# A change to a kernel

A Trainium2 kernel in raw Bass. Each change is traced through the code before it is run; then its result is given, and at the end why.

## The inputs

From the reference program:

~~~python
D_MODEL = 1024
BATCH = 1
SEQ = 256
DEPTH = 2
HY_WIDTH = 768
HY_EMB = 33
HY_FFN = 64
HY_FAST_DECAY_PCT = 0.3
HY_SLOW_DECAY_PCT = 1.5
HY_TARGET = 1e-2
HEAD_DIM = 64
ATT_GROUPS = ((128, 1), (512, 4), (2048, 16))
HEADS_PER_GROUP = 4
N_HEADS = HEADS_PER_GROUP * len(ATT_GROUPS)
ATT_WIDTH = N_HEADS * HEAD_DIM
ATT_OUT = HEADS_PER_GROUP * HEAD_DIM
ROPE_THETA = 10000.0
N_BRANCHES = 2
IN_SPLITS = (3 * HY_WIDTH, ATT_WIDTH, ATT_WIDTH, ATT_WIDTH, D_MODEL, D_MODEL)
IN_COLS = sum(IN_SPLITS)
N_EXPERTS = 16
N_GROUPS = 4
EXPERTS_PER_GROUP = N_EXPERTS // N_GROUPS
TOP_K = 2
D_EXPERT = 512
NORM_EPS = 1e-6
MASK_VALUE = -1e30
kernel_name = "hybrid_hyena_dilated_attn_grouped_moe_encoder"
_drawn_inputs = setup_inputs
def setup_inputs(seed: int = 0) -> dict:
    key = jax.random.key(seed)
    ks = iter(jax.random.split(key, 32))
    def nrm(shape, scale):
        return jax.random.normal(next(ks), shape, jnp.float32) * scale
    D, E, F = D_MODEL, N_EXPERTS, D_EXPERT
    C3 = 3 * HY_WIDTH
    return {
        "x": nrm((BATCH, SEQ, D), 1.0),
        "c": nrm((BATCH, D), 1.0),
        "norm1_g": 1.0 + nrm((DEPTH, D), 0.02),
        "norm2_g": 1.0 + nrm((DEPTH, D), 0.02),
        "w_ada": nrm((DEPTH, D, 6 * D), D ** -0.5),
        "b_ada": nrm((DEPTH, 6 * D), 0.02),
        "w_in": nrm((DEPTH, D, IN_COLS), D ** -0.5),
        "w_sc": nrm((DEPTH, 3, C3), 3 ** -0.5),
        "b_sc": nrm((DEPTH, C3), 0.02),
        "hf_w1": nrm((DEPTH, HY_EMB, HY_FFN), HY_EMB ** -0.5),
        "hf_b1": nrm((DEPTH, HY_FFN), 0.1),
        "hf_w2": nrm((DEPTH, HY_FFN, HY_FFN), HY_FFN ** -0.5),
        "hf_b2": nrm((DEPTH, HY_FFN), 0.1),
        "hf_w3": nrm((DEPTH, HY_FFN, HY_FFN), HY_FFN ** -0.5),
        "hf_b3": nrm((DEPTH, HY_FFN), 0.1),
        "hf_w4": nrm((DEPTH, HY_FFN, 2 * HY_WIDTH), 0.01),
        "hf_freq": 1.0 + nrm((DEPTH, HY_FFN), 0.01),
        "hy_bias": nrm((DEPTH, HY_WIDTH), 0.5),
        "w_br_h": nrm((DEPTH, HY_WIDTH, D), HY_WIDTH ** -0.5),
        "w_br_a": nrm((DEPTH, ATT_OUT, D), ATT_OUT ** -0.5),
        "w_out": nrm((DEPTH, D, D), D ** -0.5),
        "router_w": nrm((D, E), D ** -0.5),
        "router_bias": nrm((E,), 0.01),
        "moe_w1": nrm((DEPTH, E, D, F), D ** -0.5),
        "moe_w3": nrm((DEPTH, E, D, F), D ** -0.5),
        "moe_w2": nrm((DEPTH, E, F, D), F ** -0.5),
        "final_g": 1.0 + nrm((D,), 0.02),
    }
def setup_inputs(seed=0):
    import zlib
    import numpy as np
    out = dict(_drawn_inputs(seed))
    spreads = {}
    factors = {'hf_freq': 8.0, 'final_g': 2.796}
    for name, (base, spread) in spreads.items():
        noise = np.random.default_rng([zlib.crc32(name.encode()), seed]).standard_normal(out[name].shape)
        drawn = base * np.exp(spread * noise) if base else spread * noise
        out[name] = __import__('jax').numpy.asarray(drawn.astype(out[name].dtype))
    for name, factor in factors.items():
        out[name] = (out[name] * factor).astype(out[name].dtype)
    return out
~~~

## The kernel

This version passes the check below. Parts that the changes do not touch are left out, as marked.

~~~python
from collections import deque
from contextlib import ExitStack
import numpy as np
import concourse.bass as bass
from concourse import mybir
F32 = mybir.dt.float32
I32 = mybir.dt.int32
ALU = mybir.AluOpType
ACT = mybir.ActivationFunctionType
AX = mybir.AxisListType
P = 128
D = 1024
# ... lines 13 to 16 left out
HY = 768
NH_CH = HY // P
# ... lines 19 to 23 left out
GROUPS = 3
HPG = 4
# ... lines 26 to 32 left out
UNITS = NT * HPG
# ... lines 34 to 47 left out
RANKS = [()] * len(FIXED) + [tuple(r for r, _ in step) for step in PLAN]
TILES = [(0, 0, 1, 1)] * len(FIXED) + [tuple(e for e, (_, n) in enumerate(step) for _ in range(n)) for step in PLAN]
MOE = [(s, m, e) for s in range(STEPS) for m in range(3) for e in range(max(TILES[s]) + 1)]
TURNS = 2
W = 512
# ... lines 53 to 57 left out
IN_A = 9
# ... lines 59 to 63 left out
SEVEN = 6
HW = W // 2
# ... lines 66 to 169 left out
def trunk_kernel(nc, t, out):
    with ExitStack() as ctx:
# ... lines 172 to 182 left out
        wide = sb("wide", [P, LATE + 2 * SEQ + 2 * HW2 + TAPS + ND * 32 + (DEPTH + 2) * FFN])
# ... lines 184 to 232 left out
        prob = hy[:, 0:UNITS * KEYS].rearrange("p (u n) -> p u n", u=UNITS)
# ... lines 234 to 251 left out
        acc_start = [region(W) for _ in range(2)]
# ... lines 253 to 261 left out
        ct = [region(HW2) for _ in range(4)]
# ... lines 263 to 272 left out
        keep1, keep5 = [area[:, AREA - 4 * W + b * HW:AREA - 4 * W + (b + 1) * HW] for b in range(2)]
        both16, both15 = mtmp[:, 0:HW], mtmp[:, HW:W]
        def chunks(a, n):
            return a.rearrange("p (k n) -> p k n", n=n)
        half_h, half_d = NH_CH // 2, ND // 2
        sums_x = [chunks(hy[:, at:at + half_h * P], P)
                  for at in (4 * HY, 4 * HY + half_h * P, 5 * HY + NH_CH * SEQ, 5 * HY + NH_CH * SEQ + half_h * P)]
        sums_h = [chunks(hy[:, 12 * W:13 * W], P), chunks(hy[:, 13 * W:14 * W], P),
                  chunks(area[:, AREA - W:AREA], P), chunks(hy[:, 10 * W:11 * W], P)]
        mixed_h = [chunks(hy[:, b * HY:(b + 1) * HY], HW) for b in range(3)]
        mixed_d = [chunks(area[:, mtmp_end:mtmp_end + 2 * W], HW) for mtmp_end in (2 * D + W, 2 * D + 3 * W)]\
            + [chunks(hy[:, 8 * W:10 * W], HW)]
        sums_m = [chunks(area[:, 2 * D + (1 + b) * W:2 * D + (2 + b) * W], P) for b in range(4)]
        mixed_m = [chunks(hT[:, 4 * b:4 * b + 4, :].rearrange("p k n -> p (k n)"), HW) for b in range(2)]\
            + [chunks(hy[:, 12 * W:14 * W], HW)]
# ... lines 288 to 290 left out
        selg = [region(NT * P).rearrange("p (t s) -> p t s", t=NT) for _ in range(2)]
# ... lines 292 to 298 left out
        rt = [region(NT * NE) for _ in range(13)]
# ... lines 300 to 307 left out
        small = [region(NE) for _ in range(3)]
# ... lines 309 to 314 left out
        square, placed, fitted = [region(NE * NE).rearrange("p (a b) -> p a b", a=NE) for _ in range(3)]
# ... lines 316 to 319 left out
        better = [region(NT * NG * EPG * EPG).rearrange("p (a e f) -> p a e f", a=NT * NG, e=EPG) for _ in range(3)]
        ahead_g = [region(NT * NG * NG).rearrange("p (t g h) -> p t g h", t=NT, g=NG) for _ in range(3)]
        gscore, grank, chosen = [region(NT * NG).rearrange("p (t g) -> p t g", t=NT) for _ in range(3)]
# ... lines 323 to 327 left out
        def hw4(l, b, n):
            rows = slice(l * FFN, (l + 1) * FFN)
# ... lines 330 to 407 left out
        p_pt = sem("p_pt")
        a_pt = sem("a_pt")
# ... lines 410 to 417 left out
        p_gate = sem("p_gate")
        a_gate = sem("a_gate")
        p_br = sem("p_br")
        p_sev = sem("p_sev")
# ... lines 422 to 424 left out
        v_mix = sem("v_mix")
# ... lines 426 to 461 left out
        def spill_sems(tag):
            return {n: sem(f"{n}_{tag}") for n in (
# ... lines 464 to 466 left out
        def head(L):
# ... lines 468 to 472 left out
            yield from (("in", 8), ("in", IN_A), ("ada", N_LATE), ("ada", N_LATE + 1), ("in", IN_A + 1))
            for b in range(2):
                if L + 1 < DEPTH:
                    yield "next", b
                yield "brh", b
            for b in range(2):
                if L + 1 < DEPTH:
                    yield "next", 2 + b
                yield "in", IN_A + 2 + b
            yield from (("bra", 0), ("out", 0), ("out", 1))
        loads = []
        for L in range(DEPTH):
# ... lines 485 to 488 left out
        def place_blocks():
            landings = [0] * len(halves)
            free = [(u, None) for u in range(EXTRA)]
            for key in loads:
                L, kind, b, half = key
                if kind == "moe":
                    if (b, half) == ((0, 0, 0), 0):
                        ringed = [f for f in free if f[0] < EXTRA]
                        free = [(u, None) for u in (TABLE, EXTRA, EXTRA + 1)]\
                            + ringed[:RING] + [(EXTRA + 2, None)] + ringed[RING:] + [(EXTRA + 3, None)]
                        if L + 1 == DEPTH:
                            free.insert(12, (ROWS, None))
                    if (b, half) == ((0, 1, 0), 0):
                        free.append((TAIL, None))
                    u, old = free.pop(0)
                    while (L, u) in LAST and b[0] > LAST[L, u]:
                        u, old = free.pop(0)
                    plan[key] = halves[u], u, landings[u] + 16, [old]
                    free.append((u, key))
                else:
                    at = {u: i for i, (u, _) in enumerate(free)}
                    r = min((r for r in range(RING) if 2 * r in at and 2 * r + 1 in at),
                            key=lambda r: max(at[2 * r], at[2 * r + 1]))
                    olds = [free[at[2 * r + h]][1] for h in range(2)]
                    free = [f for f in free if f[0] // 2 != r]
                    u = 2 * r
                    plan[key] = ring[r], u, landings[u] + 16, olds[:1] if olds[0] == olds[1] else olds
                    free += [(u, key), (u + 1, key)]
                landings[u] += 16
        place_blocks()
        def slot(L, kind, b, half=None):
            space, u, value, _ = plan[L, kind, b, half]
            return space, slot_in[u], value
        def released(L, kind, b, half):
            if kind == "ada":
                return (p_ada, b + 1) if L == 0 and b < N_EARLY else (v_ada, L * N_ADA + b + 1)
            if kind == "next":
                return v_ada, (L + 1) * N_ADA + b + 1
            if kind == "in":
                if b < 4:
                    return p_u, L * NSC + 4 * b + 4
                if b < 7:
                    return p_qk, L * 6 + 2 * b - 7
                if b < IN_A:
                    return p_v, L * 3 + (1, 3)[b - 7]
                q = b - IN_A
                return (p_gate, L * 4 + 2 * q + 2) if q < 2 else (p_sev, (L * SEVEN + q) * 7 + 6)
            if kind == "brh":
                return p_sev, (L * SEVEN + b) * 7 + 6
            if kind == "bra":
                return p_br, L * 4 + 4
            if kind == "out":
                return p_sev, (L * SEVEN + 4 + b) * 7 + 7 - b
            s, m, _ = b
            if half == 0:
                return p_half, (L * STEPS + s) * 3 + m + 1
            return (p_up, (L * STEPS + s) * 2 + 1 + m) if m < 2 else (p_down, (L * STEPS + s + 1) * 2)
        def first_add(L, i):
            return L * 18 + (4 * i if i < 4 else 12 + i)
        def acc(L, n):
            if N_EARLY <= n < N_LATE:
                return acc_main[n % 2]
            return (acc_next if L or n >= N_LATE else acc_start)[n % 2]
        def rate_bank(l, n):
            return filter_bank(l, n) if l else bank[1 + n]
        def spectra_after(L, c):
            u = 2 * (c - FILTER_C)
            return range(u, u + 2) if L == 0 and c >= FILTER_C and u < 8 else ()
        def taps_after(L, c):
            return range(4 + 2 * c, 6 + 2 * c) if L == 0 and c < 2 else ()
        def nyquist_after(L, c):
            return L == 0 and c == FILTER_C + 4
        def taps_in(L, s, spot):
            return range(4 * spot, 4 * spot + 4) if L + 1 < DEPTH and s == TAPS_STEP else ()
        def spectra_in(L, s, spot):
            return range(4 * spot, 4 * spot + 4) if L + 1 < DEPTH and s == SPECTRA_STEP else ()
        def nyquist_in(L, s):
            return L + 1 < DEPTH and s == SPECTRA_STEP + 1
        def filter_bank(L, n):
            return bank[(5, 4 if L else 7)[n]]
        s_settled = sem("s_settled")
        v_ss = sem("v_ss")
        v_rs = sem("v_rs")
        a_xn1 = sem("a_xn1")
        def settle(eng):
            eng.sem_inc(s_settled, 1)
        block = ctx.enter_context(nc.Block())
        @block.sync
        def _(sp):
            sp.dma_start(zpos[0:EMB, :], t["zpos"]).then_inc(s_mlp, 16)
            sp.dma_start(hw1[:, :, :], t["hf_w1"].rearrange("l k n -> k l n")).then_inc(s_mlp, 16)
            for n, name in ((0, "hf_b1"), (3, "hf_freq")):
                sp.dma_start(hrow[n:n + 1, :], t[name].rearrange("(a l) n -> a (l n)", a=1)).then_inc(s_mlp, 16)
            for n in range(2):
                sp.dma_start(rates[32 * n:32 * n + 1, :], t["decay"][n:n + 1, :]).then_inc(s_rates, 16)
            for L, kind, b, half in loads:
                _, u, _, olds = plan[L, kind, b, half]
                dst, landing, _ = slot(L, kind, b, half)
                for old in olds:
                    if old:
                        done, value = released(*old)
                        sp.wait_ge(done, value)
                    elif u == TABLE:
                        sp.wait_ge(p_sev, L * SEVEN * 7 + 1)
                    elif u == ROWS:
                        sp.wait_ge(p_br, L * 4 + 4)
                    elif u == TAIL:
                        sp.wait_ge(v_sel, L * STEPS + 2)
                    elif u == EXTRA + 3:
                        sp.wait_ge(v_wo, (L + 1) * 8)
                    elif u == EXTRA + 2:
                        sp.wait_ge(p_sev, (L * SEVEN + 4) * 7)
                    elif u >= EXTRA:
                        sp.wait_ge(p_sev, (L * SEVEN + 2) * 7)
                if kind == "bra":
                    sp.dma_start(dst[:, 0:2 * D].rearrange("p (k f) -> p k f", f=D),
                                 t["w_br_a"][L, :, :].rearrange("(k p) f -> p k f", p=P)).then_inc(landing, 16)
                elif kind == "brh":
                    sp.dma_start(dst[:, 0:NH_CH * W].rearrange("p (k f) -> p k f", f=W),
                                 t["w_br_h"][L, :, b * W:(b + 1) * W].rearrange("(k p) f -> p k f", p=P))\
                      .then_inc(landing, 16)
                elif kind == "moe":
# ... lines 611 to 617 left out
                    elif s < len(FIXED):
                        experts = FIXED[s]
                    name, order = ("moe_w1", "moe_w3", "moe_w2")[m], "(p k) f -> p k f"
                    part = slice(half * (NF if m == 2 else ND) // 2, (half + 1) * (NF if m == 2 else ND) // 2)
                    sp.dma_start(dst.rearrange("p (k f) -> p k f", f=D if m == 2 else FE),
                                 t[name][L, experts[e], :, :].rearrange(order, p=P)[:, part, :]).then_inc(landing, 16)
                else:
                    l = L + (kind == "next")
                    src = {"ada": t["w_ada"], "next": t["w_ada"], "in": t["w_in"], "out": t["w_out"]}[kind]
                    sp.dma_start(dst[:, :].rearrange("p (k f) -> p k f", f=W),
                                 src[l, :, b * W:(b + 1) * W].rearrange("(k p) f -> p k f", p=P)).then_inc(landing, 16)
            sp.wait_ge(a_chain, DEPTH * 4 + 2)
            sp.dma_start(out[0, 0:P, 0:W], xn[:, 0, 0:W]).then_inc(s_out, 16)
            sp.wait_ge(v_fin, 3)
            sp.dma_start(out[0, P:2 * P, 0:W], xn[:, 1, 0:W]).then_inc(s_out, 16)
            sp.wait_ge(s_out, 64)
        @block.gpsimd
        def _(pool):
            pool.dma_start(hw2[:, :], t["hf_w2"].rearrange("l k n -> (l k) n")).then_inc(s_mlp23, 16)
            pool.dma_start(hw3[:, :], t["hf_w3"].rearrange("l k n -> (l k) n")).then_inc(s_mlp23, 16)
            pool.dma_start(taps0[0:FFN, :], t["hf_w4"][0, :, :]).then_inc(s_taps, 16)
            pool.dma_start(brow[:, :], t["b_ada"].rearrange("l (k p) -> (l k) p", p=P)).then_inc(s_small, 16)
            for L in range(DEPTH):
                vrow = vrows[L]
                pool.dma_start(vrow[R_N1:R_WSC, :], t["norm1_g"][L, :].rearrange("(k p) -> k p", p=P)).then_inc(s_small, 16)
                pool.dma_start(vrow[R_WSC:R_BSC, :], t["w_sc"][L, :, :].rearrange("j (k p) -> (j k) p", p=P))\
                    .then_inc(s_small, 16)
                pool.dma_start(vrow[R_BSC:R_HYB, :], t["b_sc"][L, :].rearrange("(k p) -> k p", p=P)).then_inc(s_small, 16)
                pool.dma_start(vrow[R_HYB:R_ALL, :], t["hy_bias"][L, :].rearrange("(k p) -> k p", p=P)).then_inc(s_small, 16)
                pool.dma_start(b2[:, L, :, :], t["b_ada"][L, 3 * D:5 * D].rearrange("(a p k) -> p a k", a=2, p=P))\
                    .then_inc(s_small, 16)
            pool.dma_start(n2[:, :, :], t["norm2_g"].rearrange("l (p k) -> p l k", p=P)).then_inc(s_small, 16)
            for L in range(DEPTH):
                if L == 0:
                    _, landing, value = slot(0, "in", 0)
                    pool.wait_ge(landing, value)
                    pool.dma_start(cst[:, C_IC:C_ALL], t["cst"][:, C_IC:C_ALL]).then_inc(s_rest, 16)
                    pool.dma_start(router[:, :, :], t["router_w"].rearrange("(p k) e -> p k e", p=P)).then_inc(s_rest, 16)
                    pool.dma_start(rbias[:, :], t["router_bias"].rearrange("(a n) -> a n", a=1).to_broadcast([P, NE]))\
                        .then_inc(s_rest, 16)
                else:
                    pool.wait_ge(v_layer, L + 1)
                    settle(pool)
                    pool.dma_start(cst[:, C_IC:C_IC + 4 * W], t["cst"][:, C_IC:C_IC + 4 * W]).then_inc(s_rest, 16)
                for n, g in ((2, g1b), (5, g2b)):
                    pool.dma_start(g[:, :], t["b_ada"][L, n * D:(n + 1) * D].rearrange("(a n) -> a n", a=1)
                                   .to_broadcast([P, D])).then_inc(s_gbias, 16)
                pool.wait_ge(v_sh, 2 * L + 1)
                settle(pool)
                for j in range(4):
# ... lines 668 to 673 stand in the diff
                    for b in range(2):
                        for n in range(2):
                            src = t["hf_w4"][1, :, b * HY + n * HW2:b * HY + (n + 1) * HW2]
                            if (b, n) == (1, 1):
                                src = src.rearrange("k (a f) -> k a f", f=P)
                            pool.dma_start(hw4(1, b, n), src).then_inc(s_taps, 16)
            pool.wait_ge(p_up, DEPTH * STEPS * 2)
            settle(pool)
            pool.dma_start(fing, t["final_g"].rearrange("(a n) -> a n", a=1).to_broadcast([P, D])).then_inc(s_fing, 16)
            pool.wait_ge(s_out, 64)
        @block.tensor
        def _(pe):
            def mm(dst, lhsT, rhs, start, stop):
                return pe.matmul(dst, lhsT, rhs, start=start, stop=stop, skip_group_check=True)
            def keep_clock(b, n):
                for _ in range(n):
                    mm(bank[b][:, 0:2 * P], ident, cst[:, C_ID:C_ID + 2 * P], True, True)
            def keep_clock_short(b, n):
                for _ in range(n):
                    mm(bank[b][:, 0:P], ident, ident, True, True)
            for L in range(DEPTH):
                def landed(kind, b):
                    w, landing, value = slot(L, kind, b)
                    pe.wait_ge(landing, value)
                    return w
                def block_of(kind, b):
                    return landed(kind, b)[:, :].rearrange("p (k f) -> p k f", f=W)
                def ada_post(n, l=L):
                    pe.wait_ge(v_ada, l * N_ADA + n + 1)
                    part = acc(l, n)
                    if n // 2 in (2, 5):
                        q = (n // 2 == 5) * 2 + n % 2
                        if q >= 1:
                            pe.wait_ge(v_mod, l * 4 + q)
                        elif l == 0:
                            pe.wait_ge(a_ks, 8)
                        mm(bank[7 if n < N_LATE else 1][:, :], ones, part, True, True).then_inc(p_mod, 1)
                    elif n // 2 in (3, 4):
# ... lines 712 to 743 left out
                def taps(u, l):
# ... lines 745 to 752 left out
                    dst = filter_bank(l, n)[:, 0:HW2]
                    if (l, b, n) == (1, 1, 1):
                        dst = dst.rearrange("p (a f) -> p a f", f=P)
                    mm(dst, fh[l * FFN:(l + 1) * FFN, first:first + P], hw4(l, b, n), True, True).then_inc(p_kt, 1)
# ... lines 757 to 765 left out
                if L == 0:
# ... lines 767 to 775 left out
                    for s, w in ((1, hw2), (2, hw3)):
                        pe.wait_ge(a_fh, s)
                        settle(pe)
                        for l in range(DEPTH):
                            rows = slice(l * FFN, (l + 1) * FFN)
# ... lines 781 to 864 left out
                def conv_back(c):
# ... lines 866 to 869 left out
                    part = slice(c * P, (c + 1) * P)
# ... lines 871 to 913 left out
                def scores(tt):
                    if tt:
                        pe.wait_ge(v_s, L * NT + tt)
                    for xx in range(2):
                        for hh in range(HPG):
                            rows = slice(hh * HALF, (hh + 1) * HALF)
                            mm(bank[hh][:, 0:SEQ], qr[rows, 0, xx, tt * P:(tt + 1) * P], kr[rows, 0, xx, :],
                               xx == 0, xx == 1)
                    for c in range(2):
                        part = slice((2 * tt + c) * CLASS, (2 * tt + c + 1) * CLASS)
                        for g in (1, 2):
                            for xx in range(2):
                                for hh in range(HPG):
                                    rows = slice(hh * HALF, (hh + 1) * HALF)
# ... lines 928 to 931 left out
                def turn_prob(u):
                    pe.wait_ge(v_p, L * UNITS + u + 1)
                    if u:
                        pe.wait_ge(a_pt, L * UNITS + u)
                    for b in range(KEYS // P):
                        last = pe.transpose(bank[5][:, b * P:(b + 1) * P], prob[:, u, b * P:(b + 1) * P], ident)
                    last.then_inc(p_pt, 1)
                def values(u):
                    tt, hh = u // HPG, u % HPG
                    pe.wait_ge(a_pt, L * UNITS + u + 1)
                    rows, cols = slice(hh % 2 * HD, hh % 2 * HD + HD), slice(hh * HD, (hh + 1) * HD)
# ... lines 943 to 949 left out
                def gate(q, tt, half):
                    w = block_of("in", IN_A + q)
# ... lines 952 to 956 left out
                    if half:
                        last.then_inc(p_gate, 1)
# ... lines 959 to 966 left out
                for u in range(UNITS):
# ... lines 968 to 986 left out
                def seven(i, w, src, sums, mixed, kc):
                    n = L * SEVEN + i
                    X, Y, V = (bank[b][:, 0:HW] for b in ((2, 3, 7) if i < 4 else ((3, 1, 2), (0, 3, 1))[i - 4]))
                    added = first_add(L, i)
                    sum0 = L * 12 + i // 2 * 4
                    def product(dst, left, right, start, between=None):
                        for k in range(kc):
                            if between and k == kc - 1:
                                between(0)
                            last = mm(dst, left(k), right(k), start and k == 0, k == kc - 1)
                        last.then_inc(p_sev, 1)
                    def of(h, tt):
                        return lambda k: src[:, h * kc + k, tt * P:(tt + 1) * P]
                    def whole(h, c):
                        return lambda k: w[:, h * kc + k, c * HW:(c + 1) * HW]
                    def summed(j):
                        return lambda k: sums[j][:, k, :]
                    def combined(j):
                        return lambda k: mixed[j][:, k, :]
# ... lines 1006 to 1017 left out
                    pe.wait_ge(v_mix, n * 4 + 1)
# ... lines 1019 to 1021 left out
                    elif i < 4:
                        pe.wait_ge(v_sev, added)
                    elif i == 5:
                        pe.wait_ge(v_wo, L * 8 + 3)
                    pe.wait_ge(v_sum, sum0 + 2)
                    pe.wait_ge(v_mix, n * 4 + 2)
# ... lines 1028 to 1031 left out
                    pe.wait_ge(v_mix, n * 4 + 3)
# ... lines 1033 to 1037 left out
                    pe.wait_ge(v_mix, n * 4 + 4)
# ... lines 1039 to 1050 left out
                for q in range(2):
                    wv = landed("brh", q)[:, 0:NH_CH * W].rearrange("p (k f) -> p k f", f=W)
                    seven(q, wv, x0T, sums_x, mixed_h, half_h)
                    if L + 1 < DEPTH and q == 0:
                        ada_post(1, L + 1)
                for q in (2, 3):
                    seven(q, block_of("in", IN_A + q), hT, sums_h, mixed_d, half_d)
# ... lines 1058 to 1085 left out
                for n in range(2):
                    seven(4 + n, block_of("out", n), mT, sums_m, mixed_m, half_d)
# ... lines 1088 to 1112 left out
                def up(s, which):
                    n = L * STEPS + s
                    for k in range(ND):
                        if k % (ND // 2) == 0:
                            ws = []
                            for e in range(max(TILES[s]) + 1):
                                w, landing, value = slot(L, "moe", (s, which, e), k // (ND // 2))
                                pe.wait_ge(landing, value)
# ... lines 1121 to 1140 left out
                def down(s):
                    n = L * STEPS + s
                    pe.wait_ge(a_actT, n + 1)
                    for part in range(2):
                        ws = []
                        for e in range(max(TILES[s]) + 1):
                            w, landing, value = slot(L, "moe", (s, 2, e), part)
                            pe.wait_ge(landing, value)
# ... lines 1149 to 1255 left out
        def _(sc):
# ... lines 1257 to 1265 left out
            for L in range(DEPTH):
# ... lines 1267 to 1300 left out
                for c in range(NSC):
# ... lines 1302 to 1304 left out
                    dst = x0T[:, c, :] if c < NH_CH else zvT[:, c - NH_CH, :] if c < 2 * NH_CH else tmp[:, 0:SEQ]
                    sc.activation(dst, bank[c % 4][:, 0:SEQ], ACT.Identity,
# ... lines 1307 to 1321 left out
                def keep_values(n, dst, src):
                    sc.wait_ge(p_v, L * 3 + n + 1)
                    sc.activation(dst.rearrange("p a n -> p (a n)"), src[:, :], ACT.Copy).then_inc(a_v, 1)
                def keep_products(i):
                    n = L * SEVEN + i
# ... lines 1327 to 1332 left out
                    for j, (kept, b) in enumerate(zip((keep1, keep5), ((2, 3), (3, 1), (0, 3))[max(0, i - 3)])):
                        sc.wait_ge(p_sev, n * 7 + j + 1)
                        sc.activation(kept, bank[b][:, 0:HW], ACT.Copy).then_inc(a_sev, 1)
                def open_quarters(i):
                    n = L * SEVEN + i
                    sc.wait_ge(p_sev, n * 7 + 4)
                    sc.activation(sg[:, i % 2, 0, 0:HW], bank[2][:, 0:HW], ACT.Sigmoid).then_inc(a_gate, 1)
                    for j, (src, tt, c) in enumerate(((both15, 1, 1), (both16, 0, 1), (keep1, 1, 0))):
                        sc.wait_ge(v_sev, first_add(L, i) + 2 + j)
                        sc.activation(sg[:, i % 2, tt, c * HW:(c + 1) * HW], src, ACT.Sigmoid).then_inc(a_gate, 1)
                def open_gate(q, tt):
                    sc.wait_ge(p_gate, L * 4 + 2 * q + tt + 1)
# ... lines 1345 to 1351 left out
                for u in range(UNITS):
                    sc.wait_ge(p_pt, L * UNITS + u + 1)
                    if u:
                        sc.wait_ge(p_o, L * UNITS + u)
# ... lines 1356 to 1358 left out
                sc.wait_ge(p_o, (L + 1) * UNITS)
# ... lines 1360 to 1372 left out
                def square_part(n, j):
                    tt, c = ((0, 0), (1, 1), (0, 1), (1, 0))[j]
                    cols = slice((2 * n + c) * HW, (2 * n + c + 1) * HW)
# ... lines 1376 to 1493 left out
        def _(dv):
# ... lines 1495 to 1508 left out
            for L in range(DEPTH):
# ... lines 1510 to 1515 left out
                def ada_part(n, k, l=L, kind="ada"):
                    w, landing, value = slot(L, kind, n)
                    part, c = acc(l, n), cpad[:, k, 0:1]
                    wk = w[:, k * W:(k + 1) * W]
                    if k == 0:
                        dv.wait_ge(landing, value)
                        if n >= 2 or kind == "next":
                            dv.wait_ge(p_mod, l * N_ADA + n - 1)
                        link(dv.tensor_scalar(part, wk, c, None, ALU.mult))
                    elif k < ND - 1:
# ... lines 1526 to 1531 left out
                def ada_gate(n):
                    if n // 2 in (2, 5):
                        g = g1b if n // 2 == 2 else g2b
                        cols = slice((n % 2) * W, (n % 2 + 1) * W)
# ... lines 1536 to 1557 left out
                def angle(s):
# ... lines 1559 to 1563 left out
                    link(dv.tensor_scalar(fk, fk, MAGIC, None, ALU.subtract))
# ... lines 1565 to 1567 left out
                def shift_and_scale(l):
                    dv.wait_ge(p_mod, l * N_ADA + N_EARLY)
                    cols = slice(0, 2 * ND)
# ... lines 1571 to 1624 left out
                for c in range(NSC):
                    dv.wait_ge(a_u, L * NSC + c + 1)
                    dst = x0T[:, c, :] if c < NH_CH else zvT[:, c - NH_CH, :] if c < 2 * NH_CH else tmp[:, 0:SEQ]
                    src = bank[c % 4]
                    link(dv.scalar_tensor_tensor(dst[:, 1:SEQ], src[:, 0:SEQ - 1], vT[:, R_WSC + c:R_WSC + c + 1],
                                                 dst[:, 1:SEQ], ALU.mult, ALU.add))
                    w2c = R_WSC + 2 * NSC + c
                    last = dv.scalar_tensor_tensor(dst[:, 0:SEQ - 1], src[:, 1:SEQ], vT[:, w2c:w2c + 1],
                                                   dst[:, 0:SEQ - 1], ALU.mult, ALU.add)
                    if c >= 2 * NH_CH:
                        link(last)
                        z = zvT[:, c - 2 * NH_CH, :]
                        last = dv.tensor_tensor(z, z, dst, ALU.mult)
                    last.then_inc(v_u, 1)
                    if c >= 2 * NH_CH:
# ... lines 1640 to 1642 left out
                        dv.tensor_tensor(pair[:, 1, :], z[:, 0:P], z[:, SEQ - 1:P - 1:-1], ALU.subtract).then_inc(v_fold, 1)
# ... lines 1644 to 1657 left out
                def second_shift_and_scale():
                    dv.wait_ge(s_gbias, L * 96 + 96)
                    cols = slice(3 * ND, 5 * ND)
# ... lines 1661 to 1667 left out
                def rope(g):
                    dv.wait_ge(p_qk, L * 6 + g + 1)
                    dst = (qr if g < GROUPS else kr)[:, g % GROUPS, :, :]
# ... lines 1671 to 1677 left out
                    if g == GROUPS:
                        last = dv.tensor_tensor(dst, turned, crossed, ALU.add)
                    else:
                        for xx in range(2):
                            last = dv.tensor_tensor(dst[:, xx, :].rearrange("p (r j) -> p r j", r=CLASSES),
# ... lines 1683 to 1686 left out
                def conv_product(u):
# ... lines 1688 to 1693 left out
                    cols = slice(n * HW2, (n + 1) * HW2)
# ... lines 1695 to 1700 left out
                    dv.tensor_tensor(Kr[:, m, cols], ct[0], ct[1], ALU.subtract)
                    dv.tensor_tensor(Ks[:, m, cols], ct[2], ct[3], ALU.add).then_inc(v_z, 1)
                def conv_out(c):
# ... lines 1704 to 1709 left out
                    link(dv.tensor_tensor(far, far, odd[:, P - 1::-1], ALU.subtract))
                    dv.tensor_tensor(x0T[:, c, :], x0T[:, c, :], zvT[:, c, :], ALU.mult).then_inc(v_y, 1)
                def softmax(tt):
                    part = slice(tt * HPG, (tt + 1) * HPG)
                    for hh in range(HPG):
                        u = tt * HPG + hh
                        dv.wait_ge(p_s, L * UNITS + u + 1)
# ... lines 1717 to 1733 left out
                conv_product(0)
                conv_product(1)
                ada_parts(8, 4, 8)
                rope(2)
                conv_product(2)
                conv_product(3)
                ada_parts(8, 8, 12)
                rope(3)
                for c in range(4):
                    conv_out(c)
                ada_parts(8, 12, 16)
                rope(4)
                for c in range(4, NH_CH):
                    conv_out(c)
                keep_rows()
                rope(5)
                for tt in range(NT):
                    softmax(tt)
                second_shift_and_scale()
                ada_parts(N_LATE, 0, 2 * ND)
                def next_part(i):
                    if L + 1 < DEPTH:
                        ada_part(i // ND, i % ND, L + 1, "next")
                def next_sums(n):
                    for k in range(ND):
                        next_part(n * ND + k)
                def operands(i):
                    if i < 2:
                        return x0T, sums_x, mixed_h, half_h, "brh", i
                    if i < 4:
                        return hT, sums_h, mixed_d, half_d, "in", IN_A + i
                    return mT, sums_m, mixed_m, half_d, "out", i - 4
                def sum_of(i, j):
                    src, sums, _, kc, _, _ = operands(i)
                    lo, hi = slice(0, kc), slice(kc, 2 * kc)
                    a11, a12, a21, a22 = (src[:, h, tt * P:(tt + 1) * P] for tt in range(NT) for h in (lo, hi))
                    a, b, op = ((a21, a22, ALU.add), (sums[0], a11, ALU.subtract), (a11, a21, ALU.subtract),
                                (a12, sums[1], ALU.subtract))[j]
# ... lines 1772 to 1797 stand in the diff
                        dv.wait_ge(a_gate, L * 12 + 7)
                    dv.wait_ge(a_sev, n * 2 + 1)
                    dv.wait_ge(p_sev, n * 7 + 3)
                    dv.tensor_tensor(both16, bank[(7, 2, 1)[max(0, i - 3)]][:, 0:HW], keep1, ALU.add)\
                      .then_inc(v_sev, 1)
                    dv.wait_ge(a_sev, n * 2 + 2)
                    link(dv.tensor_tensor(both15, keep1, keep5, ALU.add))
                def merge(i, tt, c, part):
                    cols = slice(i * W + c * HW, i * W + (c + 1) * HW)
                    return dv.tensor_tensor(merged[:, tt, cols], part, sg[:, i, tt, c * HW:(c + 1) * HW], ALU.mult)
                def quarter(i, j):
                    n = L * SEVEN + i
                    dst, b, tt, c = ((both15, 7, 1, 1), (both16, 3, 0, 1), (keep1, 7, 1, 0))[j]
                    dv.wait_ge(p_sev, n * 7 + 5 + j)
                    dv.wait_ge(v_sev, first_add(L, i) + 1)
                    dv.tensor_tensor(dst, bank[b][:, 0:HW], dst, ALU.add).then_inc(v_sev, 1)
                    if i < 2:
                        dv.wait_ge(v_sev, first_add(L, i) + 2 + j)
                        last = merge(i, tt, c, dst)
                        if j:
                            last.then_inc(v_br, 1)
                        else:
                            merge(i, 0, 0, bank[2][:, 0:HW])
                def block_in_seven(i, parts):
                    at = [parts[0]]
                    def fill(n):
# ... lines 1824 to 1843 stand in the diff
                    quarter(i, 2)
                    fill(ND)
                for j in range(4):
                    sum_of(0, j)
                ada_gate(N_LATE)
                for j in range(2):
                    sum_of(2, j)
                ada_gate(N_LATE + 1)
                next_sums(0)
# ... lines 1853 to 1861 stand in the diff
                block_in_seven(3, (3 * ND + 1, 4 * ND))
                def add_to_merged(q):
                    for tt in range(NT):
                        dv.wait_ge(a_gate, L * 12 + 11 + (q - 2 and tt))
                        dv.wait_ge(p_br, L * 4 + 2 * (q - 2) + tt + 1)
                        cols = slice((q % 2) * W, (q % 2 + 1) * W)
                        link(dv.tensor_tensor(mtmp, bank[(1, 4)[tt]][:, :], sg[:, q % 2, tt, :], ALU.mult))
                        dv.tensor_tensor(merged[:, tt, cols], merged[:, tt, cols], mtmp, ALU.add).then_inc(v_br, 1)
                        dv.wait_ge(v_br, L * 8 + 2 * q + tt + 1)
                def gated_cols(n, c):
                    return g1b[:, (2 * n + c) * HW:(2 * n + c + 1) * HW]
                def with_x(n):
                    parts = ((both16, 0, 1), (both15, 1, 1), (keep1, 1, 0))
                    for dst, tt, c in parts:
                        last = dv.tensor_tensor(dst, dst, gated_cols(n, c), ALU.mult)
                    link(last)
                    for dst, tt, c in parts:
                        last = dv.tensor_tensor(dst, dst, x[:, tt, (2 * n + c) * HW:(2 * n + c + 1) * HW], ALU.add)
                    link(last)
                def add_to_x(n, j):
                    m, b, tt, c, part = ((4, (3, 0)[n], 0, 0, None), (5, (2, 1)[n], 1, 1, both15),
                                         (6, (1, 3)[n], 0, 1, both16), (7, (2, 1)[n], 1, 0, keep1))[j]
                    cols = slice((2 * n + c) * HW, (2 * n + c + 1) * HW)
                    dv.wait_ge(p_sev, (L * SEVEN + 4 + n) * 7 + m)
# ... lines 1886 to 1917 stand in the diff
                    add_to_x(1, j)
                dv.wait_ge(a_chain, L * 4 + 2)
                dv.scalar_tensor_tensor(sse[:, :], ssq[:, 0, :], EPS, ssq[:, 1, :], ALU.add, ALU.add).then_inc(v_sse, 1)
                dv.wait_ge(v_sse, 2 * L + 1)
                dv.tensor_tensor(sse[:, :], sse[:, :], ssq[:, 2, :], ALU.add).then_inc(v_sse, 1)
                add_to_x(1, 3)
                def keep_xT(tt):
                    dv.wait_ge(p_tr, L * 8 + 4 + 2 * tt + 1)
                    dv.tensor_copy(xT[:, tt, 0:4, :].rearrange("p k s -> p (k s)"), bank[4 + 2 * tt][:, :])\
                      .then_inc(v_xT, 1)
                keep_xT(0)
                keep_xT(1)
                dv.wait_ge(v_sse, 2 * L + 2)
                dv.wait_ge(a_sq, L * 2 + 2)
                dv.tensor_tensor(ss[:, :], ssq[:, 3, :], sse[:, :], ALU.add)
                link(dv.reciprocal(rs[:, :], rs[:, :]))
                link(dv.scalar_tensor_tensor(ss[:, :], ss[:, :], -0.5, rs[:, :], ALU.mult, ALU.mult))
                link(dv.tensor_tensor(ss[:, :], ss[:, :], rs[:, :], ALU.mult))
                link(dv.scalar_tensor_tensor(rs[:, :], ss[:, :], 1.5, rs[:, :], ALU.add, ALU.mult))
                dv.wait_ge(p_shift_lg, 2 * L + 2)
                for tt in range(NT):
                    last = dv.scalar_tensor_tensor(rb[logit][:, tt, :], bank[2][:, tt * NE:(tt + 1) * NE],
                                                   rs[:, tt:tt + 1], shift_logit, ALU.mult, ALU.add)
                last.then_inc(v_lg_oh, 1)
                def per_group(r):
                    return r.rearrange("p (a e) -> p a e", e=EPG)
                groups4 = [P, NT * NG, EPG, EPG]
                among = [P, NT, NG, NG]
                dv.wait_ge(a_score_xn, 2 * L + 1)
                link(dv.tensor_tensor(rb[biased], rb[score], rbias[:, :].unsqueeze(1).to_broadcast([P, NT, NE]), ALU.add))
                b3 = per_group(rt[biased])
                link(dv.tensor_tensor(better[0], b3.unsqueeze(2).to_broadcast(groups4),
                                      b3.unsqueeze(3).to_broadcast(groups4), ALU.is_gt))
                link(dv.tensor_tensor(better[1], better[0], upper.unsqueeze(1).to_broadcast(groups4), ALU.mult))
                link(dv.tensor_tensor(better[2], better[1], better[1].rearrange("p a e f -> p a f e"), ALU.subtract))
                link(dv.tensor_reduce(per_group(rt[ahead]), better[2], AX.X, ALU.add))
                link(dv.tensor_tensor(per_group(rt[top]), per_group(rt[ahead]),
                                      two.unsqueeze(1).to_broadcast([P, NT * NG, EPG]), ALU.is_lt))
                link(dv.tensor_tensor(rt[tA], rt[top], rt[biased], ALU.mult))
# ... lines 1957 to 1960 left out
                link(dv.tensor_tensor(ahead_g[2], ahead_g[1], ahead_g[1].rearrange("p t g h -> p t h g"), ALU.subtract))
# ... lines 1962 to 1997 left out
                def accumulate(s):
                    n = L * STEPS + s
                    k = 0
                    for tt in range(NT):
                        for h in range(2):
                            cols = slice(h * W, (h + 1) * W)
# ... lines 2004 to 2011 left out
                link(dv.tensor_scalar(rt[pos_], rt[pos_], 1.0, None, ALU.subtract))
# ... lines 2013 to 2015 left out
                dv.tensor_tensor(rt[oh2], rt[oh], rt[oh1], ALU.subtract)
# ... lines 2017 to 2049 left out
                link(dv.tensor_tensor(where, token[:, 0:2, :].rearrange("p j t -> p (j t)").unsqueeze(1)
                                      .to_broadcast([P, STEPS, 2 * NT]),
                                      step0.unsqueeze(2).to_broadcast([P, STEPS, 2 * NT]), ALU.subtract))
# ... lines 2053 to 2055 left out
                for s in range(STEPS):
# ... lines 2057 to 2078 left out
                    for h in range(2):
                        cols = slice(h * W, (h + 1) * W)
# ... lines 2081 to 2084 left out
                with dv.If(over > 0):
                    X = spill[L]
                    dv.tensor_tensor(rb[pos_], rb[pos_], both(capc), ALU.subtract).then_inc(X["x_acc"], 1)
                    dv.wait_ge(X["x_acc"], 1)
                    settle(dv)
                    with dv.Fori(0, NE) as e:
                        for b in range(TURNS):
# ... lines 2092 to 2097 left out
                            dv.tensor_scalar(colp, colp, float(b * P), None, ALU.subtract).then_inc(X["x_sel"], 1)
# ... lines 2099 to 2110 left out
                            for h in range(2):
                                cols = slice(h * W, (h + 1) * W)
# ... lines 2113 to 2115 left out
                            for tt in range(NT):
                                for h in range(2):
                                    cols = slice(h * W, (h + 1) * W)
# ... lines 2119 to 2134 left out
            for tt, h in ((0, 1), (1, 0), (1, 1)):
                cols = slice(h * W, (h + 1) * W)
# ... lines 2137 to 2141 left out
def kernel(**inputs):
# ... lines 2143 to 2146 left out
    for name in _INS:
        a = np.ascontiguousarray(inputs[name])
        arrays[f"in_{name}_dram"] = a
        t[name] = nc.dram_tensor(f"in_{name}_dram", a.shape, mybir.dt.from_np(a.dtype), kind="ExternalInput").ap()
    for name, a in zip(("cst", "decay", "zpos"), constants()):
        arrays[f"in_{name}_dram"] = a
        t[name] = nc.dram_tensor(f"in_{name}_dram", a.shape, F32, kind="ExternalInput").ap()
    out = nc.dram_tensor("out_0_dram", (1, SEQ, D), F32, kind="ExternalOutput").ap()
# ... lines 2155 to 2157 left out
~~~

## The check

Each version is built for the chip and then run in the instruction-level simulator with its race detector on. The run must end, and the outputs must be finite and agree with the reference within bounds. A version can fail by a data race, a semaphore race, a deadlock, NaN or inf, wrong values, a read of memory that it has not written, or a refusal by the build. The simulator fills memory that was never written with NaN and refuses most reads of bytes that still belong to an earlier tile. The race detector takes semaphore waits and drains, with what follows from them, as order. Queue order serves between TensorE's matmuls and transposes, except in the row-tile case below; on another engine it does not order a compute instruction's write after an earlier compute instruction's read, whatever the distance. It also counts as data races, when nothing orders them, two engines on one PSUM bank and 32-partition quadrant, reads included; two matmuls from different row tiles of one tiling mode into one bank and quadrant; and two Pool instructions in which different Q7 cores both read or both write the same 16 partitions, the cores being counted from each operand's start partition. A wait on an engine's compute instruction covers its earlier compute instructions. Most reads of SBUF or PSUM bytes last written under another tensor's name are refused, padding included.

## Change 1, to the kernel above

~~~diff
--- before.py
+++ after.py
@@ -668,6 +668,34 @@
                     half = slice(64 * (j % 2), 64 * (j % 2) + 64)
                     pool.dma_start(modT[half, (3 + j // 2) * ND:(4 + j // 2) * ND],
                                    mod_rows[32 * j:32 * j + 1, :].rearrange("a (p k) -> a p k", k=ND)).then_inc(s_gbias, 16)
+                def mix(i, j):
+                    mixed, kc, kind, b = ((mixed_h, half_h, "brh", i), (mixed_d, half_d, "in", IN_A + i), (mixed_m, half_d, "out", i - 4))[i // 2]
+                    n = L * SEVEN + i
+                    w, landing, value = slot(L, kind, b)
+                    w = w[:, 0:2 * kc * W].rearrange("p (k f) -> p k f", f=W)
+                    lo, hi = slice(0, kc), slice(kc, 2 * kc)
+                    b11, b12, b21, b22 = (w[:, h, c * HW:(c + 1) * HW] for h in (lo, hi) for c in range(2))
+                    if j == 0:
+                        pool.wait_ge(landing, value)
+                    else:
+                        pool.wait_ge(v_mix, n * 4 + j)
+                    if i == 4 and j == 0:
+                        pool.wait_ge(p_sev, n * 7)
+                    elif i and j < 2:
+                        pool.wait_ge(p_sev, (n - 1) * 7 + 2 + j)
+                    if i and j == 3:
+                        pool.wait_ge(p_sev, n * 7)
+                    dst, a, b = ((mixed[0], b12, b11), (mixed[1], b22, mixed[0]), (b12, b22, b12),
+                                 (mixed[2], b21, mixed[1]))[j]
+                    pool.tensor_tensor(dst, a, b, ALU.subtract).then_inc(v_mix, 1)
+                pool.wait_ge(p_pt, L * UNITS + 4)
+                for j in range(3):
+                    mix(0, j)
+                for i in range(SEVEN):
+                    mix(i, 3)
+                    if i + 1 < SEVEN:
+                        for j in range(3):
+                            mix(i + 1, j)
                 if L + 1 < DEPTH:
                     pool.wait_ge(p_shift_lg, 2 * L + 2)
                     settle(pool)
@@ -1772,26 +1800,6 @@
                     if j in (1, 3):
                         dv.wait_ge(v_sum, L * 12 + i // 2 * 4 + j)
                     dv.tensor_tensor(sums[j], a, b, op).then_inc(v_sum, 1)
-                def mix(i, j):
-                    _, _, mixed, kc, kind, b = operands(i)
-                    n = L * SEVEN + i
-                    w, landing, value = slot(L, kind, b)
-                    w = w[:, 0:2 * kc * W].rearrange("p (k f) -> p k f", f=W)
-                    lo, hi = slice(0, kc), slice(kc, 2 * kc)
-                    b11, b12, b21, b22 = (w[:, h, c * HW:(c + 1) * HW] for h in (lo, hi) for c in range(2))
-                    if j == 0:
-                        dv.wait_ge(landing, value)
-                    else:
-                        dv.wait_ge(v_mix, n * 4 + j)
-                    if i == 4 and j == 0:
-                        dv.wait_ge(p_sev, n * 7)
-                    elif i and j < 2:
-                        dv.wait_ge(p_sev, (n - 1) * 7 + 2 + j)
-                    if i and j == 3:
-                        dv.wait_ge(p_sev, n * 7)
-                    dst, a, b = ((mixed[0], b12, b11), (mixed[1], b22, mixed[0]), (b12, b22, b12),
-                                 (mixed[2], b21, mixed[1]))[j]
-                    dv.tensor_tensor(dst, a, b, ALU.subtract).then_inc(v_mix, 1)
                 def first_sums(i):
                     n = L * SEVEN + i
                     if i == 3:
@@ -1824,20 +1832,13 @@
                         for _ in range(min(n, parts[1] - at[0])):
                             next_part(at[0])
                             at[0] += 1
-                    mix(i, 3)
                     first_sums(i)
                     if i == 2:
                         sum_of(2, 3)
-                    if i < 3:
-                        mix(i + 1, 0)
                     fill(1)
                     quarter(i, 0)
-                    if i < 3:
-                        mix(i + 1, 1)
                     fill(2)
                     quarter(i, 1)
-                    if i < 3:
-                        mix(i + 1, 2)
                     if i == 1:
                         sum_of(2, 2)
                     fill(2)
@@ -1853,9 +1854,6 @@
                 dv.wait_ge(p_shift_lg, 2 * L + 1)
                 link(dv.tensor_copy(shift_logit, bank[1][:, 0:NE]))
                 next_sums(1)
-                dv.wait_ge(p_pt, L * UNITS + 4)
-                for j in range(3):
-                    mix(0, j)
                 block_in_seven(0, (2 * ND, 2 * ND + 3))
                 block_in_seven(1, (2 * ND + 3, 2 * ND + 5))
                 block_in_seven(2, (2 * ND + 5, 3 * ND + 1))
@@ -1886,32 +1884,24 @@
                     link(dv.tensor_tensor(keep5, bank[b][:, 0:HW], gated_cols(n, c), ALU.mult))
                     dv.tensor_tensor(x[:, tt, cols], part if j else x[:, tt, cols], keep5, ALU.add).then_inc(v_wo, 1)
                     dv.wait_ge(v_wo, L * 8 + 4 * n + j + 1)
-                mix(4, 0)
                 add_to_merged(2)
                 add_to_merged(3)
-                mix(4, 1)
                 dv.wait_ge(a_mt, L * 4 + 4)
                 sum_of(4, 0)
                 sum_of(4, 1)
-                mix(4, 2)
                 sum_of(4, 2)
                 first_sums(4)
                 sum_of(4, 3)
                 with_x(0)
                 add_to_x(0, 0)
-                mix(4, 3)
                 if L + 1 < DEPTH:
                     shift_and_scale(L + 1)
                 add_to_x(0, 1)
-                mix(5, 0)
-                mix(5, 1)
                 add_to_x(0, 2)
-                mix(5, 2)
                 add_to_x(0, 3)
                 link(dv.memset(routerA, 0.0))
                 dv.tensor_tensor(routerA[:, :, 0:NE], router[:, :, :],
                                  A2[:, :].unsqueeze(2).to_broadcast([P, ND, NE]), ALU.mult).then_inc(v_ra, 1)
-                mix(5, 3)
                 first_sums(5)
                 with_x(1)
                 for j in range(3):
~~~

### Trace

1. The diff, hunk by hunk.
- Pool: `mix` is now defined inside its layer loop. A wait on `p_pt` at `L * UNITS + 4` comes first, then the mixes for i = 0..5. They touch `mixed_h`, `mixed_d`, `mixed_m`, weight slots, `v_mix`, `p_sev` and `p_pt`.
- Vector: the definition of `mix` goes.
- `block_in_seven`: four mix calls go.
- Before the blocks: `p_pt` wait and `mix(0, 0..2)` go.
- Tail: `mix(4, *)` and `mix(5, *)` go.

2. Is the new operand set legal for Pool? `pool.tensor_tensor(dst, a, b, ALU.subtract)` takes weight slots, `hy`, `area` and `hT`, all SBUF. PSUM is never named. Shapes are [128, kc, 256], with kc = 3 or 4. All operands cover the same 128 partitions, so every Q7 core keeps to its own sixteen. No name is missing: `mixed_h`, `half_h` and `slot` are outer names, and `[i // 2]` picks tuple 0, 1 or 2 for i = 0..5. The tuple evaluates all `b` expressions, but only the chosen one reaches `slot`. Nothing is refused here.

3. Do the counts on `v_mix` still fit? Pool order is (0,0),(0,1),(0,2),(0,3),(1,0),...,(5,3), with n = 6L + i. In L = 0, (0,1) waits for 1 and (0,3) for 3; (3,2) waits for 14, after fourteen increments; (5,3) waits for 23. L = 1 starts with n = 6, and (0,1) waits for 25 after 24 + 1. One engine does all the increments. `pe.wait_ge(v_mix, n * 4 + 4)` is met by (i,3). The count holds and there is one incrementing source.

4. Can the order deadlock? (1,0) waits for `p_sev` at 2, (1,1) for 3 and (1,3) for 7. The printed waits of `seven(0)` ask for `v_mix` 1 to 4, all issued by then. (4,0) waits for 28, the end of `seven(3)`, whose four mixes precede. (5,3) waits for 35, after `seven(4)`. The next Pool wait, `p_shift_lg` at 2L + 2, was already there, and the `hf_w4` loads still follow it. Loads of `in` and `out` slots come from `sp`, which waits on `released`, not on Pool's later work. No cycle appears in the printed lines.

5. Buffer reuse inside the sevens. (i,0) overwrites `mixed[0]` and waits for product 2 of the previous seven; (i,1) waits for product 3. At i = 2 the family changes to `mixed_d` in `area[:, 2560:4608]`. Its first write waits for `p_sev` at 9, and TensorE reached that only after its waits on `v_sum` and `v_mix`. (2,3) writes `hy[:, 4096:5120]` after `p_sev` 14. At i = 4, `mixed_m` lies in `hT`; `sum_of(2, *)` and the products of sevens 2 and 3 read `hT`. The wait at 28 covers TensorE, and TensorE's `v_sum` waits cover the visible Vector reads. (4,3) writes `hy[:, 6144:7168]`, the home of `sums_h[0]` and `sums_h[1]`, also after 28. These hold on what is printed. Earlier tenants of `area` are left out.

6. Pool reading its own results: (0,1) reads `mixed[0]` after waiting for `v_mix`, and (0,3) reads `mixed[1]` after waiting for 3. The weight-slot write by (i,2) to b12 follows the read of b12 by (i,0), through its `v_mix` wait. Release of a slot waits for `p_sev`, which follows the fourth mix. Closed.

7. Now the first use of `hy`. `mixed_h = [chunks(hy[:, b * HY:(b + 1) * HY], HW) for b in range(3)]` occupies 0:768, 768:1536 and 1536:2304. The same bytes hold `prob = hy[:, 0:UNITS * KEYS]`, read by `pe.transpose(... prob[:, u, ...])`. KEYS is left out; it is a multiple of 128. `scores` makes 256 columns plus one class of keys for each of g = 1 and 2. With four classes of 64 that is 384, and 8 * 384 = 3072 = 4 * HY, exactly where `sums_x` begins. So units 0 and 1 lie under `mixed_h[0]`, 2 and 3 under `mixed_h[1]`, and 4 and 5 under `mixed_h[2]`.

8. Which waits guard each piece? `pool.wait_ge(p_pt, L * UNITS + 4)` says units 0..3 are transposed. That covers `mixed_h[0]` and `mixed_h[1]`, ending at 1536. `mix(0, 3)` writes `mixed_h[2]`, needing `p_pt` at 6. Its waits are `v_mix` at n * 4 + 3 only, since `if i and j == 3` skips i = 0. `v_mix` is Pool's own count, so it adds nothing about TensorE.

9. What ordered that write before? Vector had run both `softmax` calls, `ada_gate(N_LATE)`, `ada_gate(N_LATE + 1)`, and `dv.wait_ge(p_shift_lg, 2 * L + 1)`. These carried Vector past its own writes of `prob[:, 4]` and `prob[:, 5]`, and past TensorE work that depends on late adaptive blocks. Pool has passed none of them: its last wait before is `v_sh` at 2L + 1, of an earlier phase.

10. Does the landing of `brh` 0 bring the order indirectly? `sp` waits for the previous holders of the slots. In `head` the preceding loads are in 8, in 9, ada 10, ada 11, in 10, next 0. If the ring had four slots, holders in 9 and ada 10 would give `p_gate` at 2 and `v_ada` at 11 in layer 0. The `v_ada` value shows Vector's `prob` writes are done, but not TensorE's reads. In layer 1 there is no `next`, so with four slots `brh` 0 would follow in 9, whose release is `p_gate` at 4L + 2, halfway through the four gate counts. The ring size and the placing of gates among units are left out. No printed line makes that landing imply unit 5's transpose.

11. Correction to how strong step 10 is: if the ring had four slots and the hidden unit loop put the first gate block after unit 5's transpose, the landing would supply the order. The eight half-gates beside eight units suggest the middle of the loop instead, near unit 3, which leaves `p_pt` about 4 or 5. The finding stays probable, not certain.

12. Weighing. Counts, legality, liveness and reuse from i = 1 on close. The exposed access is `mix(0, 3)` on Pool, writing `hy[:, 1536:2304]` while TensorE may still transpose `prob` units 4 and 5. The wait at +4 stops at column 1536. The detector would report that unordered pair before any wrong value is compared. The forecast is a data race, with the hidden gate order as the main doubt.

Verdict before the run: it fails with a data race (chance of passing: 34 in 100).

### Result

The version failed with a data race.

~~~text
RaceCondition: Single-core race (core 0)
WRITE(wide) without proper synchronization with prior op READ(wide) which is PE instruction #909, but this WRITE is only synchronized with PE instructions through #900.
Prior Instruction I-2227 :  PE Matmult wait:S[a_pt]>=4 out=[dt.float32@bank5_set:[[512, 128], [1, 128]]] in=[dt.float32@cst_set:[[3336, 128], [1, 128]], dt.float32@wide_set+1536:[[10241, 128], [1, 128]]] start_tensor_calc=True stop_tensor_calc=True is_transpose=True tile_size=(128, 128) tile_position=(0, 0) 
Current Instruction I-1040 :  PL TensorTensor wait:S[v_mix]>=3 out=[dt.float32@wide_set+1536:[[10241, 128], [1, 768]]] in=[dt.float32@ring0_set+1536:[[4096, 128], [512, 3], [1, 256]], dt.float32@wide_set+768:[[10241, 128], [1, 768]]] op=AluOpType.subtract  update:S[v_mix]++1
~~~

## Trying a fix

Step 8 found it. The Pool write that waits for `v_mix` 3 is `mix(0, 3)` at `wide+1536`; the PE read that waits for `a_pt` 4 is unit 4's first transpose. The write also covers unit 5, so `p_pt` must reach `L * UNITS + 6`.

~~~diff
--- before.py
+++ after.py
@@ -692,4 +692,5 @@
                 for j in range(3):
                     mix(0, j)
+                pool.wait_ge(p_pt, L * UNITS + 6)
                 for i in range(SEVEN):
                     mix(i, 3)
~~~

Unit 5's last transpose raises `p_pt` to 6, so the wait covers every read of columns 1536 to 2304; unit 6 starts at 2304. The transposes need no mix, so no cycle appears, and no count changes. `quarter(3, 2)` still takes Vector past `p_sev` 28 before `sum_of(4, 0)` overwrites `mixed_d`. Left-out tenants of `area`, now reached by Pool instead of Vector, are the remaining risk, and it looks moderate. Chance of passing: 80 in 100.

The patched version failed with a data race.

~~~text
RaceCondition: Single-core race (core 0)
WRITE(ring0) without proper synchronization with prior op READ(ring0) which is Pool instruction #33, but this WRITE is only synchronized with Pool instructions through #32. The current op is SDMA packets on HWDGE queue of SP (qSPDynamicHW) engines 0,1,2,3,4,5,6,7,8,9,10,11,12,13,14,15 (#36 on engine 0).
Prior Instruction I-1041 :  PL TensorTensor wait:S[v_mix]>=3 out=[dt.float32@wide_set+1536:[[10241, 128], [1, 768]]] in=[dt.float32@ring0_set+1536:[[4096, 128], [512, 3], [1, 256]], dt.float32@wide_set+768:[[10241, 128], [1, 768]]] op=AluOpType.subtract  update:S[v_mix]++1
[cut]
~~~

### A second try, on top of the first

The first fault is gone: the instruction is still `mix(0, 3)`, but now it races on its weights. It reads b21 in `ring0_set+1536`, rows from `kc` = 3, 3 * 512. The current operation is an SP load reusing the slot; its line is cut. `released` frees `brh` 0 at `p_sev` 6, and Pool is covered only to #32, so TensorE's wait for `v_mix` 4 likely stands before product 7. On Vector, `mix(i, 3)` stood, except at i = 4, before `first_sums(i)`, whose `v_sev` TensorE awaits earlier; moving it to Pool broke that chain, against step 6. The release must cover TensorE's reads and the fourth mix; `p_sev` at 7 does both, `v_mix` alone would not. The same 6 stands for `in` from `q` = 2 and for `out` 1.

~~~diff
--- before.py
+++ after.py
@@ -533,11 +533,11 @@
                     return p_v, L * 3 + (1, 3)[b - 7]
                 q = b - IN_A
-                return (p_gate, L * 4 + 2 * q + 2) if q < 2 else (p_sev, (L * SEVEN + q) * 7 + 6)
+                return (p_gate, L * 4 + 2 * q + 2) if q < 2 else (p_sev, (L * SEVEN + q) * 7 + 7)
             if kind == "brh":
-                return p_sev, (L * SEVEN + b) * 7 + 6
+                return p_sev, (L * SEVEN + b) * 7 + 7
             if kind == "bra":
                 return p_br, L * 4 + 4
             if kind == "out":
-                return p_sev, (L * SEVEN + 4 + b) * 7 + 7 - b
+                return p_sev, (L * SEVEN + 4 + b) * 7 + 7
             s, m, _ = b
             if half == 0:
~~~

Product 7 consumes `mixed[2]`, so its count follows the fourth mix as well as TensorE's six earlier products, and each slot is free then. The later release could block SP, yet the `next` blocks that Vector needs before a quarter are queued ahead of the load that waits, so no cycle appears. No count or space changes. Other orders once carried by Vector's mixes, above all for left-out regions, could still show a race. Chance of passing: 77 in 100.

The patched version passed the check.

The run confirms the two repairs together; the patched version was not run on a chip. They cure both races and keep every mix on Pool. Slot reuse before product 7 is given up. The `in` and `out` edits are not proven alone. The second try guessed at left-out lines: the printed `v_sev` wait asks for `first_add(L, i)`, reached before `first_sums(i)`. Where TensorE waits for the fourth mix among its products is left out too; the pass shows only that the count of 7 suffices.

## Why change 1 failed

The rule comes from the check's text and the message: an access that conflicts with an earlier one on another engine needs an order between them, here a semaphore path. On Vector the `prob` overwrite followed `dv.wait_ge(p_shift_lg, 2 * L + 1)` and the `ada_gate` calls, which likely protected it; their TensorE side is not fully printed.

The second fault has its own rule: a slot's release must follow every reader of the slot, on whichever engine it runs. The `p_sev` count in `released` speaks for TensorE, and for a mix only where TensorE has waited for it. With the mixes on Vector, a `v_sev` wait in the left-out product lines likely carried their reads into the sixth count. Pool's fourth mix is vouched for only by a wait on `v_mix`.

A chip could be harmed: the Trainium skill's architecture page calls unsynced concurrent access a real hazard, and `prob` could be overwritten before its transpose. How often is not run.

The trace in hindsight. The forecast was right, by a true cause; steps 7 and 8 decided it. A second race stood behind it. Step 6 is false in "Release of a slot waits for `p_sev`, which follows the fourth mix": the run after the first try shows that the count of 6 for `brh` 0 does not, and the patched version waits for 7. Step 9 is false in "its last wait before is `v_sh` at 2L + 1": before this write Pool also waits for `p_pt` at 8L + 4, the landing of `brh` 0 and `v_mix` up to 24L + 3. None covers unit 4. Steps 10 and 11 rested on the left-out ring size and gate placement; the result settles that the landing supplies no order for unit 4 in layer 0.

To carry over. When work moves to another engine's queue, list for each write the last readers and writers of every aliased buffer and find the waits on the new queue that cover them, directly or through another engine. Here a partial count of four units guarded two of three destinations. Then list each read that moved, and check that whatever frees its buffer is also ordered after that read on the new engine, directly or through another engine.
